# A change to a kernel

A Trainium2 kernel in Tile for eight cores. Each change is traced through the code before it is run; then its result is given, and at the end why.

## The inputs

From the reference program:

~~~python
D_MODEL = 1024
BATCH = 1
SEQ = 1024
DEPTH = 2
CHUNK = 64
N_A_LAYERS = DEPTH // 2
N_B_LAYERS = DEPTH - N_A_LAYERS
HEAD_DIM = 64
MEM_TOKENS = 256
MEM_HEADS = 4
MEM_WIDTH = MEM_HEADS * HEAD_DIM
MIX_WIDTH = D_MODEL
LRU_WIDTH = MIX_WIDTH - MEM_WIDTH
RG_BLOCKS = 8
RG_BLOCK_WIDTH = LRU_WIDTH // RG_BLOCKS
CONV_WIDTH = 4
RG_C = 8.0
SWA_HEADS = LRU_WIDTH // HEAD_DIM
SWA_KV_HEADS = 4
SWA_GROUP = SWA_HEADS // SWA_KV_HEADS
SWA_Q_WIDTH = SWA_HEADS * HEAD_DIM
SWA_KV_WIDTH = SWA_KV_HEADS * HEAD_DIM
WINDOW = 128
WINDOW_CHUNKS = WINDOW // CHUNK
BAND = WINDOW_CHUNKS * CHUNK
D_FF = 4 * D_MODEL
N_BUCKETS = 32
MAX_DISTANCE = 128
EPS = 1e-6
NEG_INF = -1e30
kernel_name = 'yoco_rglru_swa_sink_hybrid'
~~~

The reference program's inputs, by name, type and shape, before any split over the cores:

~~~text
x: bfloat16 [1, 1024, 1024]
mem: bfloat16 [1, 256, 1024]
mem_norm_g: bfloat16 [1024]
mix_norm_g: bfloat16 [2, 1024]
mlp_norm_g: bfloat16 [2, 1024]
w_mem_kv: bfloat16 [2, 1024, 512]
w_out: bfloat16 [2, 1024, 1024]
w1: bfloat16 [2, 1024, 4096]
w2: bfloat16 [2, 4096, 1024]
a_w_in: bfloat16 [1, 1024, 1792]
a_conv_w: bfloat16 [1, 4, 768]
a_conv_b: bfloat16 [1, 768]
a_gx_w: bfloat16 [1, 8, 96, 96]
a_gx_b: bfloat16 [1, 768]
a_ga_w: bfloat16 [1, 8, 96, 96]
a_ga_b: bfloat16 [1, 768]
a_lambda: bfloat16 [1, 768]
kv_norm_g: bfloat16 [1024]
w_kv_shared: bfloat16 [1024, 512]
b_w_in: bfloat16 [1, 1024, 1024]
b_sinks: bfloat16 [1, 12]
rel_bias: bfloat16 [32, 12]
final_norm_g: bfloat16 [1024]
~~~

## The kernel

This version passes the check below. Parts that the changes do not touch are left out, as marked.

~~~python
import numpy as np
from concourse import mybir, bass
from concourse.libnrt import PhysicalAddress, get_dma_mask_from_physical, logical_to_physical_core_id
from concourse.masks import make_identity
BF = mybir.dt.bfloat16
F16 = mybir.dt.float16
F32 = mybir.dt.float32
AF = mybir.ActivationFunctionType
ALU = mybir.AluOpType
AX = mybir.AxisListType
ENG = mybir.EngineType
ARS = AF.Abs_reciprocal_sqrt
D = 1024
EPS = 1e-6
FI = 256.0
def input_shard_spec():
    return {
        "w1": (None, None, "hbm"),
        "w2": (None, "hbm", None),
        "w_mem_kv": ("core_a", None, ("core_b", "hbm")),
    }
def _buckets(rel):
    n = -rel
    half = 16
    ret = (n < 0).astype(np.int32) * half
    n = np.abs(n)
    large = 8 + (np.log(np.maximum(n, 1) / 8) / np.log(128 / 8) * 8).astype(np.int32)
    large = np.minimum(large, half - 1)
    return ret + np.where(n < 8, n, large)
def _phys(arm, r):
    lg = arm.logical
    return logical_to_physical_core_id(lg - lg % 8 + r, arm.node_id_4, trn_type="TRN2")
def _mask(arm, a, b):
    return get_dma_mask_from_physical(_phys(arm, a), _phys(arm, b))
def _send(cc, arm, dst, src, sem, target):
    pr = _phys(arm, target)
    pa = PhysicalAddress.from_phys(pr)
    m = get_dma_mask_from_physical(arm.pa.phys, pr)
    cc.remote_dma(dst, src, remote_sem=sem, pid=pa.pnc, routing_id=pa.rid, dma_engine_mask=m)
def _inc(arm, a, b):
    return bin(_mask(arm, a, b)).count("1")
def kernel(tc, ins, outs):
    nc = tc.nc
    V, S, T, G, SP = nc.vector, nc.scalar, nc.tensor, nc.gpsimd, nc.sync
    mtab = np.zeros((8, 16), np.float32)
    for r in range(8):
        mtab[r, :8] = np.arange(8) < r
        mtab[r, 8] = r > 0
        mtab[r, 9] = -8e30 if r == 0 else 0.0
    oh = np.zeros((32, 192), np.float32)
    bk = _buckets(np.arange(191) - 127)
    oh[bk, np.arange(191)] = 8.0
    mtab_d = nc.inline_tensor(mtab, name="mtab")
    oh_d = nc.inline_tensor(oh, name="onehot")
    fd = nc.dram_tensor("fbias", [12, 192], BF)
    gath = nc.dram_tensor("gath", [8, 128, 1024], BF)
    with tc.sbuf_pool(name="c", bufs=1) as cp, tc.sbuf_pool(name="w", bufs=1) as wp, \
         tc.sbuf_pool(name="b", bufs=6) as bp, tc.sbuf_pool(name="m", bufs=1) as mp, \
         tc.psum_pool(name="ps", bufs=4) as pp, tc.psum_pool(name="acc", bufs=4) as ap_:
        def ps(shape, dt=F32):
            return pp.tile(shape, dt, name="ps", tag="ps")
        def acc(shape=(128, 4, 128)):
            return [ap_.tile(list(shape), F32, name="acc", tag="acc") for _ in range(2)]
        def big(shape, dt=F32, name="big"):
            return bp.tile(shape, dt, name=name, tag="big")
        ident = cp.tile([128, 128], F16, name="ident")
        identb = cp.tile([128, 128], BF, name="identb")
        identS = cp.tile([128, 128], F16, name="identS")
        onesb = cp.tile([128, 128], BF, name="onesb")
        jm = cp.tile([128, 128], BF, name="jm")
        swp = cp.tile([128, 128], F16, name="swp")
        dumm = cp.tile([1, 8], F32, name="dumm")
        kvs = cp.tile([128, 256], F16, name="kvs")
        kvg = cp.tile([128, 8, 256], F16, name="kvg")
        pk = cp.tile([128, 12], F32, name="pk")
        pkg = cp.tile([128, 8, 12], F32, name="pkg")
        hown = cp.tile([128, 9, 128], F16, name="hown")
        hoth = cp.tile([128, 9, 128], F16, name="hoth")
        psend = cp.tile([128, 1024], F16, name="psend")
        precv = cp.tile([128, 1024], F16, name="precv")
        ksend = cp.tile([128, 2, 64], F16, name="ksend")
        kh = cp.tile([128, 2, 64], F16, name="kh")
        vown = cp.tile([128, 256], F16, name="vown")
        vb0 = cp.tile([128, 256], F16, name="vb0")
        vr = cp.tile([64, 256], F16, name="vr")
        xown = cp.tile([128, 1024], BF, name="xown", tag="xown")
        xhal = big([3, 1024], BF, name="xhal")
        mt = cp.tile([128, 16], F32, name="mt")
        gr16 = cp.tile([16, 128], BF, name="gr16")
        grm = cp.tile([8, 128], BF, name="grm")
        gr = cp.tile([24, 128], BF, name="gr")
        cw30 = cp.tile([30, 128], BF, name="cw30")
        xrT = cp.tile([128, 6, 131], F16, name="xrT", tag="xrT")
        xcT = cp.tile([128, 6, 128], F16, name="xcT")
        dg = cp.tile([128, 6, 4, 128], BF, name="dg", tag="dg")
        gw = cp.tile([128, 2, 3, 2, 384], BF, name="gw", tag="gw")
        brow = cp.tile([6, 3, 128], BF, name="brow")
        bsel = cp.tile([6, 6, 128], BF, name="bsel")
        onesf = cp.tile([128, 128], F32, name="onesf")
        dgr = mp.tile([128, 128], F32, name="dgr", tag="KT")
        dgh = mp.tile([3, 4], F32, name="dgh")
        st0 = mp.tile([128, 2], F32, name="st0")
        memt = big([128, 2, 1024], BF, name="memt")
        rb = cp.tile([32, 12], BF, name="rb")
        skb = cp.tile([128, 12], BF, name="skb")
        ohf = cp.tile([32, 192], F32, name="ohf")
        ohs = cp.tile([32, 192], BF, name="ohs")
        fsb = cp.tile([12, 192], BF, name="fsb")
        wm = wp.tile([128, 8, 128], BF, name="wm")
        win = wp.tile([128, 8, 1792], BF, name="win", tag="win")
        wo = wp.tile([128, 8, 1024], BF, name="wo", tag="wo")
        gT = cp.tile([128, 48], F32, name="gT")
        gmix0, gmix1, gmem, gmlp0, gmlp1, gkv = (gT[:, 8 * i:8 * i + 8] for i in range(6))
        cwT = cp.tile([128, 30], F32, name="cwT")
        AA = cp.tile([128, 6, 9], F32, name="AA")
        HH = cp.tile([128, 6, 9], F32, name="HH")
        cs = cp.tile([128, 6], F32, name="cs")
        sk8 = cp.tile([128, 12], F32, name="sk8")
        aw = ins["a_w_in"][0].rearrange("(k p) c -> p k c", p=128)
        def table(func):
            S.activation(dumm[:, 4:5], dumm[:, 0:1], func)
        hist = []
        def sync_dep(inst, on, why):
            tc.add_manual_dep(inst.ins, on.ins.name, mybir.DependencyInfo(mybir.DependencyClass.Sync, mybir.DependencyReason.DATA), reason=why)
        def wdma(out, in_, depth=3, after=None):
            i = SP.dma_start(out=out, in_=in_)
            if len(hist) >= depth:
                sync_dep(i, hist[-depth], "bounded prefetch")
            if after is not None:
                sync_dep(i, after, "prefetch window")
            hist.append(i)
            return i
        def load_w1(l, qs, first=None):
            out = []
            for q in qs:
                t = wp.tile([128, 8, 512], BF, name="w1", tag=f"w1{q}")
                src = ins["w1"][l].rearrange("(k p) c -> p k c", p=128)
                for h in range(2):
                    wdma(t[:, :, h * 256:h * 256 + 256], src[:, :, q * 512 + h * 256:q * 512 + h * 256 + 256], after=first)
                    first = None
                out.append(t)
            return out
        def load_w2(l):
            out = []
            for q in range(4):
                t = wp.tile([128, 4, 1024], BF, name="w2", tag=f"w2{q}")
                for h in range(2):
                    r0_ = q * 512 + h * 256
                    wdma(t[:, 2 * h:2 * h + 2, :], ins["w2"][l, r0_:r0_ + 256, :].rearrange("(k p) c -> p k c", p=128))
                out.append(t)
            return out
        def transp(xn, idn, dt):
            t = ps([128, 8, 128], dt)
            for k in range(8):
                T.transpose(t[:, k, :], xn[:, k * 128:(k + 1) * 128], idn[:])
            return t
        def evac_g(dst, src, g, k0=0, n=8, dve=5):
            w = src.shape[2]
            V.tensor_tensor(dst[:, k0:k0 + dve, :], src[:, 0:dve, :], g[:, k0:k0 + dve].unsqueeze(2).to_broadcast([128, dve, w]), ALU.mult)
            for i in range(dve, n):
                S.activation(dst[:, k0 + i, :], src[:, i, :], AF.Copy, scale=g[:, k0 + i:k0 + i + 1])
        def evac_h(dst, A, g, i):
            for j in (0, 2):
                k = 4 * i + j
                V.tensor_tensor(dst[:, k:k + 2, :], A[i][:, j:j + 2, :], g[:, k:k + 2].unsqueeze(2).to_broadcast([128, 2, 128]), ALU.mult)
        def evac_T(dst, A, g):
            for i in range(2):
                evac_h(dst, A, g, i)
        def rstd_bcast(sq, w, tag):
            t = ps([128, w])
            for k in range(8):
                T.matmul(t[:], lhsT=onesb[:], rhs=sq[:, k, :], start=(k == 0), stop=(k == 7))
            r = mp.tile([128, w], F32, name="rb_", tag=tag)
            S.activation(r[:], t[:], ARS, scale=1.0 / D, bias=EPS)
            return r
        with tc.manual_schedule(), tc.collective(
                replica_groups=[list(range(8))],
                shared_outs=[kvg[:], pkg[:], hoth[:], precv[:], kh[:], vr[:], gath[1:8]], sems=15) as cc:
            s_kv, s_rg, s_h0, s_p0, s_hal, s_hv, s_h1, s_p1, *s_o = cc.sems
            V.memset(gw[:].rearrange("p a b c d -> p (a b c d)").bitcast(F32), 0.0)
            S.dma_start(out=cw30[24:30, :], in_=ins["a_lambda"][0].rearrange("(n c) -> n c", c=128))
            S.dma_start(out=cw30[0:24, :], in_=ins["a_conv_w"][0].rearrange("w (n c) -> (w n) c", c=128))
            S.dma_start(out=gr16[:], in_=ins["mix_norm_g"].rearrange("l (k p) -> (l k) p", p=128))
            SP.dma_start(out=win[:, 0:2, 768:1152], in_=aw[:, 0:2, 768:1152])
            pid = SP.partition_id()
            SP.dma_start(out=xown[:], in_=ins["x"][0, bass.ds(pid * 128, 128), :])
            pm = ((pid + 7) % 8)
            SP.dma_start(out=xhal[:], in_=ins["x"][0, bass.ds(pm * 128 + 125, 3), :])
            SP.dma_start(out=win[:, 2:8, 768:1152], in_=aw[:, 2:8, 768:1152])
            SP.dma_start(out=mt[:], in_=mtab_d[bass.ds(pid, 1), :].to_broadcast([128, 16]))
            def load_gate(j, wn, sel):
                src = ins[wn][0].rearrange("(g m) h k -> m h g k", g=2)
                for m, i, p0, p1, h0 in [((0, 0, 0, 96, 0), (1, 0, 96, 128, 0), (1, 1, 0, 64, 32), (2, 1, 64, 128, 0), (2, 2, 0, 32, 64), (3, 2, 32, 128, 0))[e] for e in sel]:
                    SP.dma_start(out=gw[p0:p1, j, i, :, 96 * m:96 * m + 96], in_=src[m, h0:h0 + p1 - p0, :, :])
            def load_bias(j, bn):
                SP.dma_start(out=brow[:, j, :], in_=ins[bn][0].rearrange("(n c) -> n c", c=128))
            SP.dma_start(out=win[:, :, 1152:1536], in_=aw[:, :, 1152:1536])
            load_bias(0, "a_conv_b")
            load_gate(0, "a_ga_w", range(3))
            SP.dma_start(out=memt[:], in_=ins["mem"][0].rearrange("(t p) d -> p t d", p=128))
            load_gate(0, "a_ga_w", range(3, 6))
            load_bias(1, "a_ga_b")
            load_bias(2, "a_gx_b")
            SP.dma_start(out=grm[:], in_=ins["mem_norm_g"].rearrange("(k p) -> k p", p=128))
            wdma(win[:, :, 0:384], aw[:, :, 0:384])
            load_gate(1, "a_gx_w", range(6))
            SP.dma_start(out=wm[:], in_=ins["w_mem_kv"][0].rearrange("(k p) c -> p k c", p=128))
            wdma(win[:, :, 384:768], aw[:, :, 384:768])
            SP.dma_start(out=gr[0:16, :], in_=ins["mlp_norm_g"].rearrange("l (k p) -> (l k) p", p=128))
            SP.dma_start(out=gr[16:24, :], in_=ins["kv_norm_g"].rearrange("(k p) -> k p", p=128))
            SP.dma_start(out=win[:, :, 1536:1792], in_=aw[:, :, 1536:1792])
            SP.dma_start(out=rb[:], in_=ins["rel_bias"][:, :])
            SP.dma_start(out=skb[:], in_=ins["b_sinks"][0:1, :].to_broadcast([128, 12]))
            SP.dma_start(out=ohf[:], in_=oh_d[:, :])
            def load_wo(h, **kw):
                wdma(wo[:, 2 * h:2 * h + 2, :], ins["w_out"][0, 256 * h:256 * h + 256, :].rearrange("(k p) c -> p k c", p=128), depth=2, **kw)
            load_wo(0)
            load_wo(1)
# ... lines 219 to 224 left out
            V.memset(onesf[:], 1.0)
            table(ARS)
            wps = ap_.tile([128, 512], F32, name="acc", tag="acc")
            def warm(n):
                for _ in range(n):
                    T.matmul(wps[:, 0:128], lhsT=identb[:], rhs=identb[:], start=True, stop=True)
# ... lines 231 to 241 left out
            hT0 = cp.tile([128, 8, 131], F16, name="hT0", tag="hT0")
            t = transp(xown, identb, BF)
            th = ps([128, 8, 4], BF)
            for k in range(8):
                T.transpose(th[:, k, 0:3], xhal[:, k * 128:(k + 1) * 128], identb[0:3, 0:3])
            S.activation(psend[:], xown[:], AF.Square, accum_out=st0[:, 0:1])
            S.activation(st0[:, 0:1], st0[:, 0:1], ARS, scale=1.0 / D, bias=EPS)
            S.activation(precv[0:3, :], xhal[:], AF.Square, accum_out=st0[0:3, 1:2])
            S.activation(st0[0:3, 1:2], st0[0:3, 1:2], ARS, scale=1.0 / D, bias=EPS)
            V.tensor_tensor(hT0[:, 0:4, 3:131], t[:, 0:4, :], gmix0[:, 0:4].unsqueeze(2).to_broadcast([128, 4, 128]), ALU.mult)
            V.tensor_tensor(hT0[:, :, 0:3], th[:, :, 0:3], gmix0.unsqueeze(2).to_broadcast([128, 8, 3]), ALU.mult)
            V.tensor_tensor(hT0[:, 4:8, 3:131], t[:, 4:8, :], gmix0[:, 4:8].unsqueeze(2).to_broadcast([128, 4, 128]), ALU.mult)
            V.tensor_scalar(dgr[:], ident[:], st0[:, 0:1], None, ALU.mult)
            V.tensor_scalar(dgh[:, 0:3], ident[0:3, 0:3], st0[0:3, 1:2], mt[0:3, 8:9], ALU.mult, ALU.mult)
            S.activation(cs[:], cwT[:, 24:30], AF.Softplus, scale=-1.0)
            table(ARS)
            V.tensor_scalar(cs[:], cs[:], -4.0, None, ALU.mult)
            def xr_bank(b0):
                t = ps([128, 3, 131])
                for kk in (range(4), range(4, 8)):
                    for i in range(3):
                        c = 768 + (b0 + i) * 128
                        for k in kk:
                            T.matmul(t[:, i, :], lhsT=win[:, k, c:c + 128], rhs=hT0[:, k, :], start=(k == 0 and i == 0), stop=(k == 7), skip_group_check=True)
                return t
            t0_ = xr_bank(0)
# ... lines 268 to 270 left out
            r0 = mp.tile([128, 131], F32, name="r0", tag="KS")
            V.tensor_copy(r0[:], tr[:, 0:131])
            warm(5)
            t1_ = xr_bank(3)
            for b0, t in ((0, t0_), (3, t1_)):
                V.tensor_tensor(xrT[:, b0:b0 + 3, :], t[:], r0[:].unsqueeze(1).to_broadcast([128, 3, 131]), ALU.mult)
            h0n = mp.tile([128, 8, 128], F16, name="h0n", tag="h0n")
            G.tensor_tensor(h0n[:], hT0[:, :, 3:131], r0[:, 3:131].unsqueeze(1).to_broadcast([128, 8, 128]), ALU.mult)
            G.memset(AA[:], 0.0)
            G.memset(HH[:], 0.0)
            G.memset(kh[:], 0.0)
            G.memset(vr[:], 0.0)
            mnT = big([128, 8, 256], F16, name="mnT")
            dgm = mp.tile([128, 2, 128], F16, name="dgm", tag="vm")
            ssm_ = mp.tile([128, 2], F32, name="ssm_")
            for i in range(2):
                S.activation(mnT[:].rearrange("p a b -> p (a b)")[:, 1024 * i:1024 * i + 1024], memt[:, i, :], AF.Square, accum_out=ssm_[:, i:i + 1])
            S.activation(ssm_[:], ssm_[:], ARS, scale=1.0 / D, bias=EPS)
            table(AF.Tanh)
            H = [slice(0, 3), slice(3, 6)]
            for hf in range(2):
                t = ps([128, 3, 128])
# ... lines 293 to 297 left out
            for i in range(2):
                V.tensor_scalar(dgm[:, i, :], ident[:], ssm_[:, i:i + 1], None, ALU.mult)
            tx = mp.tile([128, 6, 128], F16, name="tx", tag="tx")
            z = big([128, 6, 128], F32, name="z")
            a = big([128, 6, 128], F32, name="a")
            v = big([128, 6, 128], F32, name="v")
            e2 = mp.tile([128, 6, 128], F16, name="e2", tag="e2")
            b = mp.tile([128, 6, 128], F16, name="b", tag="bb")
            hl = mp.tile([128, 6, 128], F16, name="hl", tag="hl")
            gl = mp.tile([128, 6, 128], F16, name="gl", tag="gl")
            yh = mp.tile([128, 6, 128], F16, name="yh", tag="yh")
            ya = mp.tile([128, 6, 128], F16, name="ya", tag="ya")
            yc = mp.tile([128, 6, 128], F16, name="yc", tag="yc")
            def gates(j, hf):
                tg = ps([128, 3, 128])
                T.matmul(tg[:], lhsT=brow[:, 1 + j, :], rhs=bsel[:, H[hf], :], start=True, stop=False, skip_group_check=True)
                for o in range(3):
                    src = (0, 1) if o == 0 else (0, 1, 2) if o == 1 else (1, 2)
                    for i in src:
                        T.matmul(tg[:, o, :], lhsT=gw[:, j, i, hf, o * 128:o * 128 + 128], rhs=xcT[:, 3 * hf + i, :], start=False, stop=(i == src[-1]), skip_group_check=True)
                return tg
            zs = mp.tile([128, 6], F32, name="zs")
            tg0 = [gates(0, hf) for hf in range(2)]
            wmg = mp.tile([128, 8, 128], F16, name="wmg", tag="yc")
            tgm = ap_.tile([128, 8], BF, name="acc", tag="acc")
            T.transpose(tgm[:], grm[:], identb[0:8, 0:8])
            tm = {}
            for i in range(2):
                for q in range(2):
                    tq = tm[i, q] = ap_.tile([128, 4, 128], F32, name="acc", tag="acc")
# ... lines 328 to 331 left out
            def gate_mm(hf):
                tq = ps([128, 3, 128])
                for i in range(3):
                    c = (hf * 3 + i) * 128
                    for k in range(8):
                        T.matmul(tq[:, i, :], lhsT=win[:, k, c:c + 128], rhs=h0n[:, k, :], start=(k == 0), stop=(k == 7))
                return tq
            tgt = [gate_mm(0)]
            for hf in range(2):
                S.activation(z[:, H[hf], :], tg0[hf][:], AF.Tanh, scale=0.5)
                for n in range(3 * hf, 3 * hf + 3):
                    V.scalar_tensor_tensor(z[:, n, :], z[:, n, :], 1.0, cs[:, n:n + 1].to_broadcast([128, 128]), ALU.add, ALU.mult, accum_out=zs[:, n:n + 1])
# ... lines 344 to 351 left out
            def tgate(hf):
                V.scalar_tensor_tensor(tx[:, H[hf], :], tx[:, H[hf], :], 1.0, xcT[:, H[hf], :], ALU.add, ALU.mult)
            def vmul(hf):
                V.scalar_tensor_tensor(v[:, H[hf], :], e2[:, H[hf], :], 1.0, v[:, H[hf], :], ALU.add, ALU.mult)
            def mevac(eng, i, q):
                eng(mnT[:, 4 * q:4 * q + 4, i * 128:(i + 1) * 128], tm[i, q][:])
# ... lines 358 to 371 left out
            tkv = ap_.tile([128, 256], F32, name="acc", tag="acc")
# ... lines 373 to 396 left out
            qm = mp.tile([128, 2, 128], F16, name="qm", tag="qm")
# ... lines 398 to 402 left out
            table(AF.Exp)
            cc.wait_inc(s_rg, inc, acquire=[pkg[:]])
            cc.wait_inc(s_kv, inc1, acquire=[kvg[:]])
            def mem_values(l):
                vm = mp.tile([128, 2, 2, 128], F16, name="vm", tag="vm")
                t = ps([128, 2, 2, 128], F16)
                for i in range(2):
                    for c in range(2):
                        T.transpose(t[:, i, c, :], kvg[:, 4 * l + 2 + c, i * 128:(i + 1) * 128], ident[:])
                S.copy(vm[:], t[:])
                return vm
            def mem_scores(l, qm):
                sb = [ap_.tile([128, 2, 256], F32, name="acc", tag="acc") for _ in range(2)]
                for h in range(4):
                    o = 64 * (h % 2)
                    T.matmul(sb[h % 2][:, h // 2, :], lhsT=qm[o:o + 64, h // 2, :], rhs=kvg[o:o + 64, 4 * l + h // 2, :], start=True, stop=True)
                return sb
            def mem_soft(sb, os=(0, 1), st=None):
                if st is None:
                    mx = mp.tile([128, 2, 2], F32, name="mx", tag="mx")
                    sm = mp.tile([128, 2, 2], F32, name="sm", tag="sm")
                    pe = mp.tile([128, 4, 256], F16, name="pe", tag="h0n")
# ... lines 425 to 433 left out
            def mem_norm(pe, sm, o, eng=V):
                V.reciprocal(sm[:, o, :], sm[:, o, :])
                for c in range(2):
                    eng.tensor_scalar(pe[:, 2 * c + o, :], pe[:, 2 * c + o, :], sm[:, o, c:c + 1], None, ALU.mult)
            def mem_T(pe, pT, o, pool, eng):
                t = pool.tile([128, 2, 2, 128], F16, name="acc", tag="acc") if pool else ps([128, 2, 2, 128], F16)
                for c in range(2):
                    for i in range(2):
                        T.transpose(t[:, c, i, :], pe[:, 2 * c + o, i * 128:(i + 1) * 128], ident[:])
                eng(pT[:, 2 * o:2 * o + 2], t[:])
            def mem_pv(pT, vm, pool):
                ymT = mp.tile([128, 2, 128], F16, name="ymT", tag="ymT")
                t = pool.tile([128, 2, 128], F32, name="acc", tag="acc") if pool else ps([128, 2, 128])
                for q, h in enumerate((0, 2, 1, 3)):
                    o = 64 * (h % 2)
                    for i in range(2):
                        T.matmul(t[o:o + 64, h // 2, :], lhsT=vm[:, i, h // 2, o:o + 64], rhs=pT[:, q, i, :], start=(i == 0), stop=(i == 1), skip_group_check=True)
                return ymT, t
# ... lines 452 to 456 left out
            def warm2(n):
                t = ps([128, 128])
                for _ in range(n):
                    T.matmul(t[:], lhsT=identb[:], rhs=identb[:], start=True, stop=True)
            def w_out0(n, rhs, ds, stop=False):
                for d in ds:
                    T.matmul(A[d // 4][:, d % 4, :], lhsT=wo[:, n, d * 128:d * 128 + 128], rhs=rhs, start=False, stop=stop, skip_group_check=True)
            pT = mp.tile([128, 4, 2, 128], F16, name="pT", tag="ac")
            A = acc()
            for d in range(8):
                T.matmul(A[d // 4][:, d % 4, :], lhsT=xown[:, d * 128:d * 128 + 128], rhs=identb[:], start=(d % 4 == 0), stop=False, skip_group_check=True)
            def rescan(ns):
                for n in ns:
                    V.tensor_tensor_scan(ya[:, n, :], a[:, n, :], b[:, n, :], HH[:, n, 8:9], ALU.mult, ALU.add)
            def gated(hf):
                V.tensor_tensor(yh[:, H[hf], :], ya[:, H[hf], :], gl[:, H[hf], :], ALU.mult)
# ... lines 473 to 486 left out
            for c in range(2):
                S.activation(pe[:, 2 * c, :], pe[:, 2 * c, :], AF.Copy, scale=sm[:, 0, c:c + 1])
            mem_norm(pe, sm, 1)
            mem_T(pe, pT, 0, None, S.copy)
            w_out0(3, yh[:, 3, :], range(8))
            mem_T(pe, pT, 1, None, V.tensor_copy)
            w_out0(4, yh[:, 4, :], range(8))
            ymT, t = mem_pv(pT, vm, None)
            V.tensor_copy(ymT[:], t[:])
            w_out0(5, yh[:, 5, :], range(8))
            table(ARS)
            for i in range(2):
                for c in range(2):
                    w_out0(6 + c, ymT[:, c, :], range(4 * i, 4 * i + 4), stop=(c == 1))
            def mlp(l, A, g, w1, w2, s_h, s_p, last):
                evac_T(hown, A, g)
                xh = mp.tile([128, 8, 128], F16, name="xh", tag=("tx", "e2")[l])
                sq = mp.tile([128, 8, 128], BF, name="sq", tag="sq")
                for i in range(2):
                    S.activation(sq[:, 4 * i:4 * i + 4, :], A[i][:], AF.Square)
                def up_q(src, q, ks, t=None):
                    if t is None:
                        t = ps([128, 4, 128])
                    for k, i in [(k, i) for h in (0, 2) for k in ks for i in (h, h + 1)]:
                        T.matmul(t[:, i, :], lhsT=w1[q][:, k, i * 128:(i + 1) * 128], rhs=src[:, k, :], start=(k == 0 and i == 0), stop=(k == 7), skip_group_check=True)
                    return t
                def relu_q(src, f, q, t):
                    rl = mp.tile([128, 4, 128], F16, name="rl", tag="rl", bufs=2)
                    S.activation(rl[:], t[:], AF.Relu, scale=0.25)
                    V.tensor_tensor(rl[:], rl[:], src[:, 8, :].unsqueeze(1).to_broadcast([128, 4, 128]), ALU.mult)
                    V.tensor_tensor(f[:, 4 * q:4 * q + 4, :], rl[:], rl[:], ALU.mult)
                t0 = up_q(hown, 0, range(4))
                up_q(hown, 0, range(4, 8), t0)
                r = rstd_bcast(sq, 128, "rm")
                V.tensor_scalar(hown[:, 8, :], r[:], 0.25, None, ALU.mult)
                for arm in tc.SwitchCoreId([ENG.Pool], n=128):
                    _send(cc, arm, hoth[:], hown[:], s_h, (arm.logical % 8) ^ 1)
                cc.wait_inc(s_h, 16, acquire=[hoth[:]])
                S.copy(xh[:, 0:4, :], A[0][:])
                V.tensor_copy(xh[:, 4:8, :], A[1][:])
                fown = big([128, 16, 128], F16, name="fown")
                foth = big([128, 16, 128], F16, name="foth")
                relu_q(hown, fown, 0, t0)
                if l == 0:
                    V.tensor_scalar(sk8[:], skb[:], -1.0, None, ALU.mult)
                    V.tensor_copy(ohs[:], ohf[:])
                    vm1.append(mem_values(1))
                order = ((0, 1), (0, 2), (0, 3), (1, 0), (1, 1), (1, 2), (1, 3))
                for o, q in order:
                    src, f = (hoth, foth) if o else (hown, fown)
                    relu_q(src, f, q, up_q(src, q, range(8)))
                if l == 0:
                    t = ps([12, 192])
# ... lines 540 to 542 left out
                def down(f, B, i, js=range(16)):
                    for j in js:
                        if last:
                            T.matmul(B[i][:].rearrange("p a b -> p (a b)"), lhsT=f[:, j, :], rhs=w2[j // 4][:, j % 4, i * 512:i * 512 + 512],
                                     start=(f is foth and j == 0), stop=(f is foth and j == 15), skip_group_check=True)
                        else:
                            for d in range(4):
                                c = (4 * i + d) * 128
                                T.matmul(B[i][:, d, :], lhsT=w2[j // 4][:, j % 4, c:c + 128], rhs=f[:, j, :],
                                         start=(f is foth and j == 0 and d == 0), stop=(f is foth and j == 15), skip_group_check=True)
                B = acc()
                for i in range(2):
                    down(foth, B, i)
                    if i == 0:
                        S.copy(psend[:, 0:512], B[0][:].rearrange("p a b -> p (a b)"))
                    else:
                        V.tensor_copy(psend[:, 512:1024], B[1][:].rearrange("p a b -> p (a b)"))
                for arm in tc.SwitchCoreId([ENG.Pool], n=128):
                    _send(cc, arm, precv[:], psend[:], s_p, (arm.logical % 8) ^ 1)
                cc.wait_inc(s_p, 16, acquire=[precv[:]])
                if last:
                    C = [ap_.tile([128, w], F32, name="acc", tag="acc") for w in (512, 256, 256)]
                    c0 = (0, 512, 768)
                    def own(i, js):
                        w = C[i].shape[1]
                        for j in js:
                            T.matmul(C[i][:], lhsT=fown[:, j, :], rhs=w2[j // 4][:, j % 4, c0[i]:c0[i] + w], start=False, stop=False, skip_group_check=True)
                    def theirs(i):
                        w = C[i].shape[1]
                        T.matmul(C[i][:], lhsT=ident[:], rhs=precv[:, c0[i]:c0[i] + w], start=False, stop=True, skip_group_check=True)
                    for i in range(3):
                        for d in range(C[i].shape[1] // 128):
                            T.matmul(C[i][:, d * 128:d * 128 + 128], lhsT=xh[:, c0[i] // 128 + d, :], rhs=identS[:], start=(d == 0), stop=False, skip_group_check=True)
                    own(0, range(16))
                    own(1, range(8))
# ... lines 578 to 584 left out
                C = acc()
                def theirs(i):
                    T.matmul(C[i][:].rearrange("p a b -> p (a b)"), lhsT=ident[:], rhs=precv[:, i * 512:i * 512 + 512], start=False, stop=True, skip_group_check=True)
                for i in range(2):
                    T.matmul(C[i][:], lhsT=identS[:], rhs=xh[:, 4 * i:4 * i + 4, :], start=True, stop=False, skip_group_check=True)
                    down(fown, C, i, range(8))
                    if i == 0:
# ... lines 592 to 594 left out
                theirs(1)
                return C
            vm1 = []
            win1 = wp.tile([128, 8, 1536], BF, name="win1", tag="win")
            for h in range(3):
                c0, c1 = ((1024, 1536), (0, 512), (512, 1024))[h]
                src = ins["w_kv_shared"] if h == 0 else ins["b_w_in"][0][:, c0:c1]
                wdma(win1[:, :, c0:c1], src.rearrange("(k p) c -> p k c", p=128))
            tp = cp.tile([128, 12, 128], BF, name="tp", tag="gw")
            wo1 = wp.tile([128, 8, 1024], BF, name="wo1", tag="wo")
            def load_wo1(h):
                wdma(wo1[:, 2 * h:2 * h + 2, :], ins["w_out"][1, 256 * h:256 * h + 256, :].rearrange("(k p) c -> p k c", p=128), depth=2)
            def load_bias_table():
                SP.dma_start(out=fd[:, :], in_=fsb[:])
                load_wo1(0)
                for h in range(2):
                    SP.dma_start(out=tp[64 * h:64 * h + 64], in_=bass.AP(fd, 0, ap=[[1, 64], [192, 12], [1, 128]]))
                for h in range(1, 4):
                    load_wo1(h)
            A = mlp(0, A, gmlp0, w1, w2, s_h0, s_p0, False)
            fng = cp.tile([128, 1024], BF, name="fng", tag="xrT")
            G.memset(jm[:], 0.0)
            G.affine_select(out=jm[:, 0:64], in_=jm[:, 0:64], compare_op=ALU.not_equal, fill=1.0, base=-63, pattern=[[1, 64]], channel_multiplier=1)
            G.affine_select(out=jm[:, 64:128], in_=jm[:, 64:128], compare_op=ALU.not_equal, fill=1.0, base=64 - 191, pattern=[[1, 64]], channel_multiplier=1)
            G.tensor_scalar(tp[0:64, :, 0:64], tp[0:64, :, 0:64], mt[0:64, 9:10], None, ALU.add)
            hkv = mp.tile([128, 8, 128], F16, name="hkv", tag="hl")
            hT1 = mp.tile([128, 8, 128], F16, name="hT1", tag="ac")
            sq = mp.tile([128, 8, 128], BF, name="sq", tag="sq")
            x2h = mp.tile([128, 8, 128], F16, name="x2h", tag="bb")
            def gmul(dst, g, i):
                k = slice(4 * i, 4 * i + 4)
                V.tensor_tensor(dst[:, k, :], x2h[:, k, :], g[:, k].unsqueeze(2).to_broadcast([128, 4, 128]), ALU.mult)
            for i in range(2):
                k = slice(4 * i, 4 * i + 4)
                S.activation(x2h[:, k, :], A[i][:], AF.Copy, scale=FI)
                S.activation(sq[:, k, :], x2h[:, k, :], AF.Square)
                gmul(hkv, gkv, i)
                gmul(hT1, gmix1, i)
            KT = mp.tile([128, 2, 192], F16, name="KT", tag="KT")
            tk = ps([128, 2, 128])
            def kproj(ks):
                for k in ks:
                    for p in range(2):
                        T.matmul(tk[:, p, :], lhsT=win1[:, k, 1024 + p * 128:1152 + p * 128], rhs=hkv[:, k, :], start=(k == 0 and p == 0), stop=(k == 7), skip_group_check=True)
            def vproj(ks):
                for k in ks:
                    T.matmul(tv[:], lhsT=hkv[:, k, :], rhs=win1[:, k, 1280:1536], start=(k == 0), stop=(k == 7), skip_group_check=True)
# ... lines 642 to 652 left out
            r1 = mp.tile([128, 129], F32, name="r1", tag="rm")
            S.activation(r1[:], t[:], ARS, scale=1.0 / D, bias=EPS)
            rc = r1[:, 128:129]
            def rb_(n):
                return r1[:, 0:128].unsqueeze(1).to_broadcast([128, n, 128])
            ksi = V.tensor_tensor(ksend[:], tk[:, :, 64:128], r1[:, 64:128].unsqueeze(1).to_broadcast([128, 2, 64]), ALU.mult)
            V.tensor_tensor(KT[:, :, 64:192], tk[:], rb_(2), ALU.mult)
            table(AF.Exp)
            def send_next(dst, src, sem, tile):
                for arm in tc.SwitchCoreId([ENG.Pool], n=256):
                    rk = arm.logical % 8
                    if rk < 7:
                        _send(cc, arm, dst, src, sem, rk + 1)
                    if rk > 0:
                        cc.wait_inc(sem, _inc(arm, rk - 1, rk), acquire=[tile])
            send_next(kh[:], ksend[:], s_hal, kh[:])
            w1b = load_w1(1, (0, 1), first=ksi)
            qm = mp.tile([128, 2, 128], F16, name="qm", tag="qm")
            qT = mp.tile([128, 6, 128], F16, name="qT", tag="ya")
            def q_bank(p, js, t=None):
                t = t or ps([128, 3, 128])
                for j in js:
                    for k in range(8):
                        T.matmul(t[:, j, :], lhsT=win1[:, k, (3 * p + j) * 128:(3 * p + j) * 128 + 128], rhs=hT1[:, k, :], start=(k == 0 and j == 0), stop=(k == 7), skip_group_check=True)
                return t
# ... lines 678 to 684 left out
            KS = mp.tile([128, 2, 192], F16, name="KS", tag="KS")
            pT = mp.tile([128, 4, 2, 128], F16, name="pT", tag="sq")
# ... lines 687 to 697 left out
            PP = cp.tile([128, 2, 12, 128], F16, name="PP", tag="dg")
            P, PT = PP[:, 0], PP[:, 1]
            nm = mp.tile([128, 12], F32, name="nm")
            ssm = mp.tile([128, 12], F32, name="ssm")
            es = mp.tile([128, 12], F32, name="es")
            yT = mp.tile([128, 6, 128], F16, name="yT", tag="yc")
            def hsl(bk):
                h0 = (bk // 2) * 6 + bk % 2
                return h0, slice(h0, h0 + 5, 2)
            def swa_scores(bk):
                par = bk % 2
                h0, hs = hsl(bk)
                o = 64 * par
                sb = ps([128, 3, 128])
                T.matmul(sb[:], lhsT=jm[:], rhs=tp[:, hs, :], start=True, stop=False, skip_group_check=True)
                for j in range(3):
                    h = h0 + 2 * j
                    g = h // 3
                    kt = KT if g % 2 == par else KS
                    for c in range(2):
                        T.matmul(sb[64 * c:64 * c + 64, j, :], lhsT=qT[o:o + 64, h // 2, 64 * c:64 * c + 64], rhs=kt[o:o + 64, g // 2, 64 * c:64 * c + 128],
                                 start=False, stop=(j == 2), skip_group_check=True)
                return sb
            def swa_max(bk, sb):
                h0, hs = hsl(bk)
                V.tensor_reduce(nm[:, hs], sb[:], axis=AX.X, op=ALU.max)
                V.scalar_tensor_tensor(nm[:, hs], nm[:, hs], -0.125, sk8[:, hs], ALU.mult, ALU.min)
                (V if bk > 1 else G).tensor_tensor(es[:, hs], nm[:, hs], sk8[:, hs], ALU.subtract)
            def swa_exp(bk, sb):
                h0, hs = hsl(bk)
                for j in range(3):
                    h = h0 + 2 * j
                    S.activation(P[:, h, :], sb[:, j, :], AF.Exp, scale=0.125, bias=nm[:, h:h + 1], accum_out=ssm[:, h:h + 1])
                S.activation(es[:, hs], es[:, hs], AF.Exp)
            def swa_sum(bk):
                h0, hs = hsl(bk)
                V.tensor_tensor(ssm[:, hs], ssm[:, hs], es[:, hs], ALU.add)
                V.reciprocal(ssm[:, hs], ssm[:, hs])
            def swa_norm(bk):
                h0, hs = hsl(bk)
                eng = (G, G, V, None)[bk]
                for j in range(3):
                    h = h0 + 2 * j
                    if eng is None:
                        S.activation(P[:, h, :], P[:, h, :], AF.Copy, scale=ssm[:, h:h + 1])
                    else:
                        eng.tensor_scalar(P[:, h, :], P[:, h, :], ssm[:, h:h + 1], None, ALU.mult)
            def swa_trans(bk):
                h0, hs = hsl(bk)
                t = ps([128, 3, 128], F16)
                for j in range(3):
                    T.transpose(t[:, j, :], P[:, h0 + 2 * j, :], ident[:])
                (S.copy if bk == 3 else V.tensor_copy)(PT[:, hs, :], t[:])
            def swa_pv(p):
                t = ps([128, 3, 128])
                for g in (2 * p, 2 * p + 1):
                    for c in range(2):
                        vv = vb0 if c == 0 else vown
                        for h, n in ((3 * g, 2), (3 * g + 1, 1)):
                            o = 64 * (h % 2)
                            j = h // 2 - 3 * p
                            T.matmul(t[o:o + 64, j:j + n, 64 * c:64 * c + 64], lhsT=vv[:, 64 * g:64 * g + 64], rhs=PT[:, h:h + 2 * n - 1:2, 64 * c:64 * c + 64],
                                     start=True, stop=True, skip_group_check=True)
                if p == 0:
                    V.tensor_copy(yT[:, 0:3, :], t[:])
                else:
                    V.tensor_copy(yT[:, 3:6, :], t[:])
            sc = [swa_scores(i) for i in range(2)]
            swa_max(0, sc[0])
            swa_exp(0, sc[0])
            q_bank(1, (1, 2), tq1)
            tv = ps([128, 256])
            vproj(range(8))
            swa_max(1, sc[1])
            mem_norm(pe, sm, 0)
            V.tensor_tensor(qT[:, 3:6, :], tq1[:], rb_(3), ALU.mult)
            swa_exp(1, sc[1])
            voi = S.activation(vown[:], tv[:], AF.Copy, scale=rc)
            send_next(vr[:], vown[64:128, :], s_hv, vr[:])
            w1b += load_w1(1, (2, 3), first=voi)
            w2b = load_w2(1)
            wdma(fng[:], ins["final_norm_g"].rearrange("(o d) -> o d", o=1).to_broadcast([128, 1024]))
            swa_sum(0)
            swa_norm(0)
            mem_norm(pe, sm, 1)
            mem_T(pe, pT, 0, ap_, V.tensor_copy)
            sc.append(swa_scores(2))
            swa_max(2, sc[2])
            swa_exp(2, sc[2])
            swa_sum(1)
            swa_norm(1)
            mem_T(pe, pT, 1, ap_, V.tensor_copy)
            t = ps([128, 256])
            T.matmul(t[64:128, :], lhsT=ident[0:64, 0:64], rhs=vown[0:64, :], start=True, stop=True)
            S.copy(vb0[64:128, :], t[64:128, :])
            sc.append(swa_scores(3))
# ... lines 794 to 798 left out
            A = acc()
            for i in range(2):
                T.matmul(A[i][:], lhsT=ident[:], rhs=x2h[:, 4 * i:4 * i + 4, :], start=True, stop=False, skip_group_check=True)
            def w_out1(n, y, ds, stop=False):
                for d in ds:
                    T.matmul(A[d // 4][:, d % 4, :], lhsT=wo1[:, n, d * 128:d * 128 + 128], rhs=y, start=False, stop=stop, skip_group_check=True)
            w_out1(6, ymT[:, 0, :], range(8))
            G.tensor_copy(vb0[0:64, :], vr[:])
            swa_sum(2)
            swa_norm(2)
            swa_trans(1)
            w_out1(7, ymT[:, 1, :], range(8))
            swa_pv(0)
            swa_sum(3)
            swa_norm(3)
            swa_trans(2)
            w_out1(0, yT[:, 0, :], range(8))
            swa_trans(3)
            w_out1(1, yT[:, 1, :], range(8))
            table(ARS)
            swa_pv(1)
            w_out1(2, yT[:, 2, :], range(8))
            for i in range(2):
                for n in range(3, 6):
                    w_out1(n, yT[:, n, :], range(4 * i, 4 * i + 4), stop=(n == 5))
            A = mlp(1, A, gmlp1, w1b, w2b, s_h1, s_p1, True)
            oown = cp.tile([128, 1024], BF, name="oown", tag="xown")
            fs = mp.tile([128, 4], F32, name="fs")
            fj = mp.tile([128, 512], F16, name="fj", tag="tx")
            xg = big([128, 768], F32, name="xg")
            F = [A[i][:] for i in range(3)]
            S.activation(fj[:], F[0], AF.Square, scale=FI, accum_out=fs[:, 0:1])
            V.tensor_scalar(fs[:, 0:1], fs[:, 0:1], 1.0 / D / FI / FI, EPS / FI / FI, ALU.mult, ALU.add)
            V.tensor_tensor(xg[:, 0:512], F[0], fng[:, 0:512], ALU.mult)
            S.activation(fj[:, 0:256], F[1], AF.Square, scale=FI, accum_out=fs[:, 1:2])
            V.scalar_tensor_tensor(fs[:, 3:4], fs[:, 1:2], 1.0 / D / FI / FI, fs[:, 0:1], ALU.mult, ALU.add)
            V.tensor_tensor(xg[:, 512:768], F[1], fng[:, 512:768], ALU.mult)
            S.activation(fj[:, 0:256], F[2], AF.Square, scale=FI, accum_out=fs[:, 1:2])
            S.activation(fs[:, 2:3], fs[:, 1:2], ARS, scale=1.0 / D / FI / FI, bias=fs[:, 3:4])
            rn = fs[:, 2:3]
            S.activation(oown[:, 0:384], xg[:, 0:384], AF.Copy, scale=rn)
            G.tensor_scalar(oown[:, 384:512], xg[:, 384:512], rn, None, ALU.mult)
            V.scalar_tensor_tensor(oown[:, 768:1024], F[2], rn, fng[:, 768:1024], ALU.mult, ALU.mult)
            V.tensor_scalar(oown[:, 512:768], xg[:, 512:768], rn, None, ALU.mult)
            for arm in tc.SwitchCoreId([ENG.Pool], n=256):
                rk = arm.logical % 8
                if rk:
                    _send(cc, arm, gath[rk], oown[:], s_o[rk - 1], 0)
                else:
                    for q in range(1, 8):
                        cc.wait_inc(s_o[q - 1], _inc(arm, q, 0), acquire=[gath[q]])
        o = outs[0].rearrange("b (r p) f -> (b r) p f", p=128)
        with tc.If(pid == 0):
            SP.dma_start(out=o[0][:, 0:512], in_=oown[:, 0:512])
            for q in range(1, 8):
                SP.dma_start(out=o[q], in_=gath[q])
            SP.dma_start(out=o[0][:, 512:1024], in_=oown[:, 512:1024])
~~~

## The check

Each version is built for the chip and then run in the instruction-level simulator with its race detector on. The run must end, and the outputs must be finite and agree with the reference within bounds. A version can fail by a data race, a semaphore race, a deadlock, NaN or inf, wrong values, a read of memory that it has not written, or a refusal by the build. The simulator fills memory that was never written with NaN and refuses most reads of bytes that still belong to an earlier tile. Tile gives a tile its slot at its first write; tiles of one tag take their slots in the order in which the code first writes them, while other ready work may be reordered; a deadlock over slots is found when the kernel is built.

## Change 1, to the kernel above

~~~diff
--- before.py
+++ after.py
@@ -53,7 +53,6 @@
     mtab_d = nc.inline_tensor(mtab, name="mtab")
     oh_d = nc.inline_tensor(oh, name="onehot")
     fd = nc.dram_tensor("fbias", [12, 192], BF)
-    gath = nc.dram_tensor("gath", [8, 128, 1024], BF)
     with tc.sbuf_pool(name="c", bufs=1) as cp, tc.sbuf_pool(name="w", bufs=1) as wp, \
          tc.sbuf_pool(name="b", bufs=6) as bp, tc.sbuf_pool(name="m", bufs=1) as mp, \
          tc.psum_pool(name="ps", bufs=4) as pp, tc.psum_pool(name="acc", bufs=4) as ap_:
@@ -83,6 +82,9 @@
         vown = cp.tile([128, 256], F16, name="vown")
         vb0 = cp.tile([128, 256], F16, name="vb0")
         vr = cp.tile([64, 256], F16, name="vr")
+        rdy = cp.tile([128, 1], F32, name="rdy")
+        rsg = cp.tile([128, 8], F32, name="rsg")
+        rdyg = cp.tile([128, 8, 1], F32, name="rdyg")
         xown = cp.tile([128, 1024], BF, name="xown", tag="xown")
         xhal = big([3, 1024], BF, name="xhal")
         mt = cp.tile([128, 16], F32, name="mt")
@@ -175,8 +177,8 @@
             return r
         with tc.manual_schedule(), tc.collective(
                 replica_groups=[list(range(8))],
-                shared_outs=[kvg[:], pkg[:], hoth[:], precv[:], kh[:], vr[:], gath[1:8]], sems=15) as cc:
-            s_kv, s_rg, s_h0, s_p0, s_hal, s_hv, s_h1, s_p1, *s_o = cc.sems
+                shared_outs=[kvg[:], pkg[:], hoth[:], precv[:], kh[:], vr[:], wo[:], rdyg[:], rsg[:]], sems=16) as cc:
+            s_kv, s_rg, s_h0, s_p0, s_hal, s_hv, s_rdy, s_h1, s_p1, *s_o = cc.sems
             V.memset(gw[:].rearrange("p a b c d -> p (a b c d)").bitcast(F32), 0.0)
             S.dma_start(out=cw30[24:30, :], in_=ins["a_lambda"][0].rearrange("(n c) -> n c", c=128))
             S.dma_start(out=cw30[0:24, :], in_=ins["a_conv_w"][0].rearrange("w (n c) -> (w n) c", c=128))
@@ -280,6 +282,7 @@
             G.memset(HH[:], 0.0)
             G.memset(kh[:], 0.0)
             G.memset(vr[:], 0.0)
+            G.memset(rsg[:], 0.0)
             mnT = big([128, 8, 256], F16, name="mnT")
             dgm = mp.tile([128, 2, 128], F16, name="dgm", tag="vm")
             ssm_ = mp.tile([128, 2], F32, name="ssm_")
@@ -524,6 +527,10 @@
                 cc.wait_inc(s_h, 16, acquire=[hoth[:]])
                 S.copy(xh[:, 0:4, :], A[0][:])
                 V.tensor_copy(xh[:, 4:8, :], A[1][:])
+                if last:
+                    V.tensor_copy(rdy[:], xh[:, 7, 0:1])
+                    inc_r = cc.remote_dma_broadcast_einops(rdyg[:], rdy[:], remote_sem=s_rdy, repeat="R p f -> S p R f")
+                    cc.wait_inc(s_rdy, inc_r, acquire=[rdyg[:]])
                 fown = big([128, 16, 128], F16, name="fown")
                 foth = big([128, 16, 128], F16, name="foth")
                 relu_q(hown, fown, 0, t0)
@@ -601,7 +608,7 @@
                 src = ins["w_kv_shared"] if h == 0 else ins["b_w_in"][0][:, c0:c1]
                 wdma(win1[:, :, c0:c1], src.rearrange("(k p) c -> p k c", p=128))
             tp = cp.tile([128, 12, 128], BF, name="tp", tag="gw")
-            wo1 = wp.tile([128, 8, 1024], BF, name="wo1", tag="wo")
+            wo1 = wo
             def load_wo1(h):
                 wdma(wo1[:, 2 * h:2 * h + 2, :], ins["w_out"][1, 256 * h:256 * h + 256, :].rearrange("(k p) c -> p k c", p=128), depth=2)
             def load_bias_table():
@@ -773,12 +780,12 @@
             V.tensor_tensor(qT[:, 3:6, :], tq1[:], rb_(3), ALU.mult)
             swa_exp(1, sc[1])
             voi = S.activation(vown[:], tv[:], AF.Copy, scale=rc)
-            send_next(vr[:], vown[64:128, :], s_hv, vr[:])
             w1b += load_w1(1, (2, 3), first=voi)
             w2b = load_w2(1)
             wdma(fng[:], ins["final_norm_g"].rearrange("(o d) -> o d", o=1).to_broadcast([128, 1024]))
             swa_sum(0)
             swa_norm(0)
+            send_next(vr[:], vown[64:128, :], s_hv, vr[:])
             mem_norm(pe, sm, 1)
             mem_T(pe, pT, 0, ap_, V.tensor_copy)
             sc.append(swa_scores(2))
@@ -808,9 +815,9 @@
             swa_norm(2)
             swa_trans(1)
             w_out1(7, ymT[:, 1, :], range(8))
-            swa_pv(0)
             swa_sum(3)
             swa_norm(3)
+            swa_pv(0)
             swa_trans(2)
             w_out1(0, yT[:, 0, :], range(8))
             swa_trans(3)
@@ -822,34 +829,40 @@
                 for n in range(3, 6):
                     w_out1(n, yT[:, n, :], range(4 * i, 4 * i + 4), stop=(n == 5))
             A = mlp(1, A, gmlp1, w1b, w2b, s_h1, s_p1, True)
-            oown = cp.tile([128, 1024], BF, name="oown", tag="xown")
+            N = 1024
             fs = mp.tile([128, 4], F32, name="fs")
             fj = mp.tile([128, 512], F16, name="fj", tag="tx")
-            xg = big([128, 768], F32, name="xg")
+            xg = big([128, N], F16, name="xg")
+            rs = mp.tile([128, 1], F32, name="rs")
+            rn = rs[:]
             F = [A[i][:] for i in range(3)]
+            V.tensor_copy(fs[:, 3:4], rdyg[:, 0, :])
             S.activation(fj[:], F[0], AF.Square, scale=FI, accum_out=fs[:, 0:1])
+            V.tensor_tensor(xg[:, 0:512], F[0], fng[:, 0:512], ALU.mult)
             V.tensor_scalar(fs[:, 0:1], fs[:, 0:1], 1.0 / D / FI / FI, EPS / FI / FI, ALU.mult, ALU.add)
-            V.tensor_tensor(xg[:, 0:512], F[0], fng[:, 0:512], ALU.mult)
             S.activation(fj[:, 0:256], F[1], AF.Square, scale=FI, accum_out=fs[:, 1:2])
+            V.tensor_tensor(xg[:, 512:768], F[1], fng[:, 512:768], ALU.mult)
             V.scalar_tensor_tensor(fs[:, 3:4], fs[:, 1:2], 1.0 / D / FI / FI, fs[:, 0:1], ALU.mult, ALU.add)
-            V.tensor_tensor(xg[:, 512:768], F[1], fng[:, 512:768], ALU.mult)
             S.activation(fj[:, 0:256], F[2], AF.Square, scale=FI, accum_out=fs[:, 1:2])
-            S.activation(fs[:, 2:3], fs[:, 1:2], ARS, scale=1.0 / D / FI / FI, bias=fs[:, 3:4])
-            rn = fs[:, 2:3]
-            S.activation(oown[:, 0:384], xg[:, 0:384], AF.Copy, scale=rn)
-            G.tensor_scalar(oown[:, 384:512], xg[:, 384:512], rn, None, ALU.mult)
-            V.scalar_tensor_tensor(oown[:, 768:1024], F[2], rn, fng[:, 768:1024], ALU.mult, ALU.mult)
-            V.tensor_scalar(oown[:, 512:768], xg[:, 512:768], rn, None, ALU.mult)
+            S.activation(rn, fs[:, 1:2], ARS, scale=1.0 / D / FI / FI, bias=fs[:, 3:4])
+            V.tensor_tensor(xg[:, 768:1024], F[2], fng[:, 768:1024], ALU.mult)
+            wof = wo[:].rearrange("p a b -> p (a b)").bitcast(F16)
+            pieces = ((0, 512), (512, 768), (768, 1024))
             for arm in tc.SwitchCoreId([ENG.Pool], n=256):
                 rk = arm.logical % 8
                 if rk:
-                    _send(cc, arm, gath[rk], oown[:], s_o[rk - 1], 0)
+                    o0 = (rk - 1) * N
+                    for c0, c1 in pieces:
+                        _send(cc, arm, wof[:, o0 + c0:o0 + c1], xg[:, c0:c1], s_o[rk - 1], 0)
+                    _send(cc, arm, rsg[:, rk:rk + 1], rn, s_o[rk - 1], 0)
                 else:
                     for q in range(1, 8):
-                        cc.wait_inc(s_o[q - 1], _inc(arm, q, 0), acquire=[gath[q]])
+                        cc.wait_inc(s_o[q - 1], (len(pieces) + 1) * _inc(arm, q, 0), acquire=[wof[:, (q - 1) * N:q * N], rsg[:, q:q + 1]])
+            ob = wp.tile([128, 8, 1024], BF, name="ob", tag="win")
+            for q in range(8):
+                src, sc_ = (wof[:, (q - 1) * N:q * N], rsg[:, q:q + 1]) if q else (xg[:], rn)
+                V.tensor_scalar(ob[:, q, :], src, sc_, None, ALU.mult)
         o = outs[0].rearrange("b (r p) f -> (b r) p f", p=128)
         with tc.If(pid == 0):
-            SP.dma_start(out=o[0][:, 0:512], in_=oown[:, 0:512])
-            for q in range(1, 8):
-                SP.dma_start(out=o[q], in_=gath[q])
-            SP.dma_start(out=o[0][:, 512:1024], in_=oown[:, 512:1024])
+            for q in range(8):
+                SP.dma_start(out=o[q], in_=ob[:, q, :])
~~~

### Trace

1. The hunks, in order.
   - The DRAM tensor `gath` goes.
   - `rdy` [128,1], `rsg` [128,8] and `rdyg` [128,8,1], all F32, come into pool `c`.
   - `shared_outs` loses `gath[1:8]` and gains `wo`, `rdyg`, `rsg`; `sems=16` with a new `s_rdy`.
   - `G.memset(rsg[:], 0.0)` is added.
   - `mlp` with `last` writes `rdy`, broadcasts it and waits on `s_rdy`.
   - `wo1 = wo` replaces a second tile of tag "wo".
   - `send_next(vr...)` moves behind `swa_norm(0)`.
   - `swa_pv(0)` moves behind `swa_norm(3)`.
   - The tail drops `oown`. `xg` becomes F16 [128,1024], `rs` is new, the raw rows go to rank 0's `wo` as F16, and rank 0 normalises into `ob` (tag "win") and stores.

2. Semaphores. The unpack names s_kv, s_rg, s_h0, s_p0, s_hal, s_hv, s_rdy, s_h1, s_p1, which is nine, so `s_o` holds 7. The sends use `s_o[rk - 1]`, indices 0 to 6. The count fits.

3. Removed names. `gath` was used in `shared_outs`, the send, the acquire and the store, and all four are rewritten. The waits that go with it are the seven `s_o` waits, each of which has a successor. `oown` is gone from every printed line.

4. `wo1 = wo`. Could a load of layer 1 weights overwrite pieces that `w_out0` still reads? The tile is the same, so Tile sees the DMA write against earlier matmul reads and orders it. The load calls keep their place on the SP queue. No second tile of tag "wo" remains, so there is no slot wait at all.

5. Rank 0's `wo` as a landing buffer. Could rank 3 write `wof[:, 2048:3072]` while rank 0's matmuls still read `wo1`?
   - The last reads are `w_out1(n, ..., stop=(n == 5))` for i=1, into A[1].
   - `V.tensor_copy(xh[:, 4:8, :], A[1][:])` needs those. The Trainium skill, on TensorE, says that matmuls start and complete in program order, so the A[0] group is finished too.
   - `rdy` is copied from `xh[:, 7, 0:1]`, on the same data chain, and the broadcast reads `rdy`.
   - Rank 3 waits in `cc.wait_inc(s_rdy, inc_r, acquire=[rdyg[:]])`. `V.tensor_copy(fs[:, 3:4], rdyg[:, 0, :])` then reads rank 0's entry ahead of all `xg` writes on V, and the sends need `xg`.
   
   Rank 0's reads therefore precede the remote write. The weight loads precede those reads, so they are covered as well.

6. Is `fs[:, 3:4]` damaged by that copy? The later `V.scalar_tensor_tensor(fs[:, 3:4], ...)` overwrites it in full before the `bias=fs[:, 3:4]` read. The copied value never reaches a result.

7. `s_rdy` blocking. Each core broadcasts before it waits, and the broadcast needs only `xh`, after the pair exchange `s_h`. The `psend` exchange comes later on every core. No core needs a peer's later step in order to broadcast, so no ring of waits forms. Parts of `mlp` are left out, but the printed placement is enough for this.

8. `rdyg` coverage. The pattern "R p f -> S p R f" takes [128,1] into [128,8,1], one entry per rank. On rank 0 the read entry is its own. `kvg` is likewise read at all eight indices, though its broadcast line is left out. A receiver never writes `rdyg` locally, so no local write races with an early arrival.

9. `rsg`. Could the early G memset meet a remote write? That write needs `s_rdy` from rank 0. On rank 0, Pool work after the memset (`es` in `swa_max(0)`, `P` in `swa_norm(0)`) feeds `S.activation` and the transposes. These lead to `yT`, A[1] and `rdy`. The signal is thus behind the memset by a chain of waits, not merely by queue position. On ranks 1 to 7 `rsg` stays zero, written before it is read.

10. Increments. A nonzero rank issues three pieces plus `rn`, four sends on its own `s_o[rk-1]`. Rank 0 waits for `(len(pieces) + 1) * _inc(arm, q, 0)`, that is 4 times the mask count. One sender, one semaphore and a wait for the whole sum mean that no subset can meet it. The skill's DMA warning about two transfers sharing a semaphore concerns a wait for a part of the total, which does not occur here.

11. Indices. `wof` has 8·1024 = 8192 F16 elements. Rank 1 lands at 0..1024, rank 4 at 3072..4096, rank 7 at 6144..7168. Pieces 0:512, 512:768 and 768:1024 cover `xg` exactly, and three V writes fill it with the same ranges. `rn` is written by the ARS activation before the send reads it.

12. The `ob` loop runs on all cores. On ranks 1 to 7 it reads weight bits as F16. Could that make NaN? An F16 inf or NaN needs bits from 0x7C00, which as bf16 is about 2^121; ordinary weights stay far below. Multiplied by `rsg` = 0 the result is finite, and only `tc.If(pid == 0)` stores. On rank 0 the acquire names each `wof` slice and `rsg` column before the V reads.

13. Values. F is the true row divided by 256: `relu_q` scales f by 1/256 and `identS` is paired with `FI` in `x2h`. The square uses `scale=FI`, and the sums carry 1/D/FI/FI with EPS/FI/FI, so `rn` is 256 times the true factor. `xg` holds row·g/256. At true 1 that is 0.0039, a normal F16; the subnormal step 6e-8 corresponds to about 1.5e-5 in true units, far below bf16 rounding. `F·g·rn` is the right product.

14. Operands. V reads one PSUM tensor (F) and one SBUF tensor (`fng`), which is legal. `ob` takes an F16 input with an F32 [128,1] scalar. Pool touches no PSUM in the new code.

15. Slots. `ob` at 16384 B fits in tag "win" of 28672 B, and win1's readers are finished before it. `xg` at 2048 B sits in "big", whose largest tile is 4096 B. The four new small tiles add about 128 B, small growth.

16. Moved `send_next(vr)`. It still follows `voi`, which writes `vown`, and still precedes `G.tensor_copy(vb0[0:64, :], vr[:])`. `swa_norm(0)` on Pool needs `ssm` from `swa_sum(0)`, and nothing there needs `vr`. Each rank sends before it waits, and the chain is open at rank 0.

17. Moved `swa_pv(0)`. The PSUM tile order stays trans(1), pv(0), trans(2). `swa_sum(3)` and `swa_norm(3)` allocate none and do not read pv(0)'s output. The left-out lines 794 to 798 keep their place before both.

18. Weighing. The riskiest new access is the remote write into rank 0's `wo`, closed by `V.tensor_copy(rdy[:], xh[:, 7, 0:1])` with the `s_rdy` wait. Second is the multi-send wait, closed by the factor 4. No printed line shows a fault; what remains is builder behaviour around a shared pool tile with a bitcast view. The forecast is a pass.

Verdict before the run: it passes the check (chance of passing: 80 in 100).

### Result

The version passed the check.

## Why change 1 passed

A near version produced NaN or inf:

~~~text
concourse.bass_interp.WorkerFailure: Worker process crashed during simulation: 4 (exit code 1), 5 (exit code 1), 6 (exit code 1), 7 (exit code 1), 8 (exit code 1)
Worker 4 raised bass_rust.NonfiniteError: xg_3676 has 5 nan elements, 0.015140503875968991%
(The other workers' errors are in this exception's `raised`, and on stderr.)
~~~

From that version to this one (the hunks that bear on the fault; 3 others are left out):

~~~diff
--- before.py
+++ after.py
@@ -828,9 +830,10 @@
                     w_out1(n, yT[:, n, :], range(4 * i, 4 * i + 4), stop=(n == 5))
             A = mlp(1, A, gmlp1, w1b, w2b, s_h1, s_p1, True)
-            N = 1032
+            N = 1024
             fs = mp.tile([128, 4], F32, name="fs")
             fj = mp.tile([128, 512], F16, name="fj", tag="tx")
             xg = big([128, N], F16, name="xg")
-            rn = xg[:, 1024:1026].bitcast(F32)
+            rs = mp.tile([128, 1], F32, name="rs")
+            rn = rs[:]
             F = [A[i][:] for i in range(3)]
             V.tensor_copy(fs[:, 3:4], rdyg[:, 0, :])
@@ -845,5 +848,5 @@
             V.tensor_tensor(xg[:, 768:1024], F[2], fng[:, 768:1024], ALU.mult)
             wof = wo[:].rearrange("p a b -> p (a b)").bitcast(F16)
-            pieces = ((0, 512), (512, 768), (768, 1026))
+            pieces = ((0, 512), (512, 768), (768, 1024))
             for arm in tc.SwitchCoreId([ENG.Pool], n=256):
                 rk = arm.logical % 8
@@ -852,11 +855,12 @@
                     for c0, c1 in pieces:
                         _send(cc, arm, wof[:, o0 + c0:o0 + c1], xg[:, c0:c1], s_o[rk - 1], 0)
+                    _send(cc, arm, rsg[:, rk:rk + 1], rn, s_o[rk - 1], 0)
                 else:
                     for q in range(1, 8):
-                        cc.wait_inc(s_o[q - 1], len(pieces) * _inc(arm, q, 0), acquire=[wof[:, (q - 1) * N:(q - 1) * N + 1026]])
+                        cc.wait_inc(s_o[q - 1], (len(pieces) + 1) * _inc(arm, q, 0), acquire=[wof[:, (q - 1) * N:q * N], rsg[:, q:q + 1]])
             ob = wp.tile([128, 8, 1024], BF, name="ob", tag="win")
             for q in range(8):
-                src = wof[:, (q - 1) * N:(q - 1) * N + 1026] if q else xg[:, 0:1026]
-                V.tensor_scalar(ob[:, q, :], src[:, 0:1024], src[:, 1024:1026].bitcast(F32), None, ALU.mult)
+                src, sc_ = (wof[:, (q - 1) * N:q * N], rsg[:, q:q + 1]) if q else (xg[:], rn)
+                V.tensor_scalar(ob[:, q, :], src, sc_, None, ALU.mult)
         o = outs[0].rearrange("b (r p) f -> (b r) p f", p=128)
         with tc.If(pid == 0):
~~~

The check reads an operand as numbers of the dtype by which the instruction accesses it, and in the near version the F32 scale lay inside an F16 tile that was sent as F16: `rn = xg[:, 1024:1026].bitcast(F32)`. The last piece, `(768, 1026)`, carried those four bytes as two F16 numbers.

The message fits that piece: 5 NaN elements at 0.01514…% means 33024 elements, which is 128 × 258. The low half of an F32 is arbitrary mantissa bits, and as F16 it is non-finite when five particular bits are all ones. That is about 4 in 128, close to the 5 reported. The high half would need a scale of about 2^121, and columns 768 to 1023 are made by the same line in the version that passed, so the NaNs are the low halves. The decisive rule is the message's: in a send such as this one, a non-finite element in the operand that it reads, at the dtype by which it is read, ends the run, though a copy would only move its bytes.

In this version `rn` is `rs[:]`, an F32 tile. It travels by its own send into the F32 `rsg`, the pieces end at 1024, and the wait asks for `(len(pieces) + 1) * _inc(arm, q, 0)`. The scale is now written, sent and read as F32 throughout.

The remote write into rank 0's `wo` holds through `V.tensor_copy(rdy[:], xh[:, 7, 0:1])`, after the last `w_out1`. The receivers' `V.tensor_copy(fs[:, 3:4], rdyg[:, 0, :])` comes before every `xg` write.

On a chip. No chip run of this version is shown, and a pass in the simulator leaves that open.

The trace in hindsight. The forecast was right. Steps 5 and 10 decided it: the `rdy` chain and the factor 4.

One thing is false in step 5: "Rank 3 waits in `cc.wait_inc(s_rdy, ...". That call only announces the count and holds no engine; the waiting is done by the V read of `rdyg`, which step 5 names next. "waits on `s_rdy`" in step 1 is the same slip. The order found still stands.

Step 14 has `rsg` as an F32 scalar but does not see that a scale carried in F16 would fail.

Step 13 takes the value of `identS` from a left-out line. The pass settles in the simulator the doubts of step 18 about the shared `wo` tile and its bitcast view.

To carry over. When a change packs an F32 scalar into a 16-bit tile that is sent or copied at the 16-bit dtype, check whether the halves are read as numbers: arbitrary mantissa bits can be NaN to the checker.
